# A change to a kernel

A Trainium2 kernel in Tile. Each change is traced through the code before it is run; then its result is given, and at the end why.

## The inputs

From the reference program:

~~~python
D_MODEL = 1024
BATCH = 1
SEQ = 1024
DEPTH = 2
CTX_LEN = 256
GRID_W = 64
N_EVEN = (DEPTH + 1) // 2
N_ODD = DEPTH // 2
A_GROUPS = 4
A_GROUP_DIM = 128
A_WIDTH = A_GROUPS * A_GROUP_DIM
A_CHUNK = 128
B_HEADS = 4
B_HEAD_DIM = 128
B_WIDTH = B_HEADS * B_HEAD_DIM
B_CONV = 3
GDN_CHUNK = 64
AB_SPLITS = (A_WIDTH, 2 * A_WIDTH, 2 * A_WIDTH + 3 * B_WIDTH, 2 * A_WIDTH + 4 * B_WIDTH,
             2 * A_WIDTH + 4 * B_WIDTH + 2 * B_HEADS)
AB_IN = 2 * A_WIDTH + 4 * B_WIDTH + 4 * B_HEADS
AB_MIX = A_WIDTH + B_WIDTH
C_HEADS = 8
C_NOPE = 128
C_ROPE = 64
C_VDIM = 128
C_Q_LORA = 384
C_KV_LORA = 256
C_IN = C_Q_LORA + C_KV_LORA + C_ROPE
Q_BLOCK = 128
ROPE_THETA = 10000.0
D_FF = 2816
FFN_CONV = 3
EPS = 1e-6
kernel_name = 'hybrid_gmlp_gdn_mla_convffn_prefix'
~~~

The reference program's inputs, by name, type and shape:

~~~text
x: float32 [1, 1024, 1024]
c: float32 [1, 1024]
ctx: float32 [1, 256, 1024]
c_ctx: float32 [1024]
ada_w: float32 [2, 1024, 6144]
ada_b: float32 [2, 6144]
norm1_g: float32 [2, 1024]
norm2_g: float32 [2, 1024]
ab_w_in: float32 [1, 1024, 3088]
a_ln_g: float32 [1, 512]
a_ln_b: float32 [1, 512]
a_ws: float32 [1, 4, 128, 128]
a_bs: float32 [1, 4, 128]
b_conv_w: float32 [1, 3, 1536]
b_a_log: float32 [1, 2, 4]
b_dt_bias: float32 [1, 2, 4]
b_norm_g: float32 [1, 128]
ab_w_out: float32 [1, 1024, 1024]
mla_w_in: float32 [1, 1024, 704]
mla_q_norm_g: float32 [1, 384]
mla_kv_norm_g: float32 [1, 256]
mla_w_uq: float32 [1, 384, 1536]
mla_w_ukv: float32 [1, 256, 2048]
mla_w_out: float32 [1, 1024, 1024]
ffn_w_up: float32 [2, 1024, 5632]
ffn_conv_w: float32 [2, 3, 5632]
ffn_w_down: float32 [2, 2816, 1024]
final_g: float32 [1024]
~~~

## The kernel

This version passes the check below. Parts that the changes do not touch are left out, as marked.

~~~python
import math
from contextlib import ExitStack
import concourse.bass as bass
import concourse.tile as tile
from concourse import mybir
F32 = mybir.dt.float32
F32R = mybir.dt.float32r
AF = mybir.ActivationFunctionType
ALU = mybir.AluOpType
AX = mybir.AxisListType
PSUM = bass.MemoryType.PSUM
DRAM = bass.MemoryType.DRAM
P = 128
D = 1024
KD = D // P
SEQ = 1024
CTX = 256
NT = SEQ + CTX
NC = NT // P
# ... lines 20 to 22 left out
NH = 4
CHN = [(0, 256), (256, 512), (768, 512)]
ROUNDS = [[0, 1, 2, 9], [3, 8, 4, 7], [5, 6]]
# ... lines 26 to 28 left out
QLT = 3
KVT = 2
# ... lines 31 to 37 left out
def drain(*gens):
    for g in gens:
        for _ in g:
            pass
def weave(main, fill, n=1, rest=True):
    for _ in main:
        for _ in range(n):
            next(fill, None)
    if rest:
        drain(fill)
# ... lines 48 to 59 left out
        for _ in g:
            yield
class Kern:
    def stream(self, pool, srcs, shape, tag, eng, bufs_raw=2, bufs=2):
        made = {}
        def get(i):
            if i not in made and i < len(srcs):
                made[i] = self.weights(pool, srcs[i], shape, tag, eng, bufs_raw, bufs)
            return made.get(i)
        return get
    def __init__(self, nc, tc, I, out, dbg=None):
        self.nc, self.tc, self.I, self.out, self.dbg = nc, tc, I, out, dbg or {}
# ... lines 72 to 84 left out
    def bank(self, name="b"):
        return self.ps.tile([P, 512], F32, tag="b", name=name)
    def cast(self, eng, dst, src):
        nc = self.nc
        if eng == "act":
            nc.scalar.activation(dst, src, AF.Copy)
        elif eng == "pool":
            nc.gpsimd.tensor_scalar(dst, src, 1.0, 0.0, op0=ALU.mult, op1=ALU.add)
        else:
            nc.vector.tensor_copy(dst, src)
    def split(self, hi, lo, src, eng):
        self.cast(eng, hi, src)
        self.nc.vector.tensor_tensor(lo, src, f(hi), ALU.subtract)
    def mm3(self, ps, ws, xs, first=True, last=True):
# ... lines 99 to 104 left out
    def weights(self, pool, src, shape, tag, eng, bufs_raw=2, bufs=2):
        nc = self.nc
        raw = pool.tile(shape, F32, tag=tag + "r", name=tag + "r", bufs=bufs_raw)
# ... lines 108 to 118 left out
    def rnorm(self, tmp, xs, cn, d, res):
        nc = self.nc
        g = min(4, len(xs))
        ps = self.bank("nsum")
        last = {i % g: i for i in range(len(xs))}
        for i, x in enumerate(xs):
            sq = tmp("sq")[:, :cn]
# ... lines 126 to 141 left out
    def rsqrt(self, r, m, t):
        nc = self.nc
        self.act(t, m, AF.Ln)
        self.act(r, t, AF.Exp, scale=-0.5)
        nc.scalar.activation(t, r, AF.Square)
        nc.vector.scalar_tensor_tensor(out=t, in0=t, scalar=-0.5, in1=m, op0=ALU.mult, op1=ALU.mult)
        nc.vector.scalar_tensor_tensor(out=r, in0=t, scalar=1.5, in1=r, op0=ALU.add, op1=ALU.mult)
    def affine(self, t, k, gs, sh, hi, lo):
        self.nc.scalar.activation(t, t, AF.Identity, scale=gs[:, k:k + 1], bias=sh[:, k:k + 1])
# ... lines 151 to 159 left out
    def ada(self, pool, tag, l, tiles, bufs):
        nc = self.nc
        last, m = None, None
        def finish(u, m):
            ps = self.bank("adat")
            for t in range(4):
                nc.tensor.transpose(ps[:, t * P:(t + 1) * P], m[:, t * P:(t + 1) * P], self.ident)
            md = self.mod[l][:, 4 * u:4 * u + 4, :]
            nc.vector.tensor_reduce(md, ps.rearrange("p (t g r) -> p t r g", t=4, g=4)[:, :, 0:2, :],
                                    axis=AX.X, op=ALU.add)
            nc.vector.tensor_tensor(md, md, bc(self.adab[:, l, 4 * u:4 * u + 4], 2, 2), ALU.add)
# ... lines 171 to 205 left out
    def ffn(self, l, hv, xv, segs, cs, first, g2, G, fill=None, tail=None):
# ... lines 207 to 210 left out
        with ExitStack() as es:
            wp = es.enter_context(tc.tile_pool(name="ffw", bufs=2))
# ... lines 213 to 228 left out
            def up(ci, chunks, pump):
# ... lines 230 to 233 left out
                def group(half, c0, cn):
                    raw, y = raws[half], ys[half]
# ... lines 236 to 264 left out
            def wdown(ci, tag):
                raw = wp.tile([P, D], F32, tag="wur", name="wdr", bufs=3)
# ... lines 267 to 277 left out
            for gi, g in enumerate(groups):
# ... lines 279 to 287 left out
                for ci in g:
                    a = up(ci, first if ci == 0 else cs, pump)
                    if ci == g[-1]:
                        drain(prev)
# ... lines 292 to 296 left out
            if fill is not None:
                drain(fill)
            pend = iter(())
            for c0, cn in cs:
# ... lines 301 to 303 left out
                drain(pend)
                if tail is not None:
                    pend = tail(self.carve(sp, n), c0, cn)
                    next(pend)
            drain(pend)
    def carve(self, sp, n):
        a = sp.tile([P, n], F32, tag="raw", name="ca")
# ... lines 311 to 320 left out
    def conv_taps(self, y, raw, w, segs):
        nc = self.nc
        for s0, sn, _ in segs:
            e = s0 + sn
            nc.vector.scalar_tensor_tensor(out=y[:, s0 + 1:e], in0=raw[:, s0:e - 1], scalar=w[:, 0:1],
                                           in1=y[:, s0 + 1:e], op0=ALU.mult, op1=ALU.add)
            nc.vector.scalar_tensor_tensor(out=y[:, s0:e - 1], in0=raw[:, s0 + 1:e], scalar=w[:, 2:3],
                                           in1=y[:, s0:e - 1], op0=ALU.mult, op1=ALU.add)
    def proj(self, w, hh, hl, c0, cn):
        ps = self.bank("proj")[:, :cn]
# ... lines 331 to 333 left out
    def mixer0(self, l0c, gp):
        nc, tc, I, dr = self.nc, self.tc, self.I, self.dr
# ... lines 336 to 339 left out
        wp = tc.alloc_tile_pool(name="qkvw", bufs=2)
        with tc.tile_pool(name="x0", bufs=1, side="right") as xp:
# ... lines 342 to 344 left out
        get = self.stream(wp, [I["w_t"][ct] for ct in order], [P, KD, P], "wi", "pool", 3)
        kqp = tc.alloc_tile_pool(name="kq", bufs=1, side="right")
        kq = kqp.tile([P, 2, NH, NC, P], F32, name="kq")
        ada = self.ada(wp, "wir", 0, range(16, 48), 3)
        with tc.tile_pool(name="qkvs", bufs=2) as sp:
# ... lines 350 to 367 left out
        with tc.tile_pool(name="gpre", bufs=2) as sp:
            def chunks():
# ... lines 370 to 381 left out
                next(invs[done])
            weave(self.proj_u(get, 12, ug, hh, hl), chunks())
        self.dump("t4", dr["t4"])
        inv = chain(*invs)
        with tc.tile_pool(name="gmv", bufs=2) as sp:
            wv = [sp.tile([P, KD, 512], F32R, name=f"wv{a}", bufs=1) for a in "hl"]
            weave(self.gate(get, 16, range(2), ug, hh, hl), chain(self.spatial_weights(wp, wv), inv), 1, False)
            weave(self.spatial(sp, hh, hl, *wv), inv, 1, False)
        l0c.release()
        self.wo = tc.alloc_tile_pool(name="wo0", bufs=2, side="right")
        self.wo_get = self.stream(self.wo, [I["w_out0"][0, ot] for ot in range(KD)], [P, 4, P], "wo", "pool")
        self.yp = tc.alloc_tile_pool(name="y0", bufs=1, side="right")
        yh = self.yp.tile([P, 4, NT], F32R, name="yah")
        yl = self.yp.tile([P, 4, NT], F32R, name="yal")
        def ya():
            for c0 in range(0, NT, 256):
                t = self.yp.tile([P, 4, 256], F32, tag="yr", name="yr", bufs=2)
                nc.sync.dma_start(t, dr["ya"][:, :, c0:c0 + 256])
                yield
                self.split_y(yh[:, :, c0:c0 + 256], yl[:, :, c0:c0 + 256], t)
# ... lines 402 to 404 left out
        ug.release()
        bp.release()
        wp.release()
# ... lines 408 to 422 stand in the diff
        xs = []
        for c0, cn in CHN:
            x = xp.tile([P, KD, cn], F32, name=f"x0_{c0}")
            nc.sync.dma_start(x, I["x"][:, :, c0:c0 + cn])
            xs.append(x)
        for x, (c0, cn) in zip(xs, CHN):
            res = []
            drain(self.rnorm(tmps, [x[:, k, :] for k in range(KD)], cn, D, res))
            for k in range(KD):
                (nc.gpsimd if k % 3 == 2 else nc.vector).tensor_tensor(x[:, k, :], x[:, k, :], res[0], ALU.mult)
        drain(ada)
        self.consts()
        self.sh1, self.gs1 = self.modv(0, 0), self.gains(0, 1, self.ng[:, 0])
        for x, (c0, cn) in zip(xs, CHN):
            r = 1 if c0 < CTX else 0
            for k in range(KD):
                self.affine(x[:, k, :], k, self.gs1[:, r, :], self.sh1[:, r, :], hh[:, k, c0:c0 + cn],
# ... lines 440 to 446 stand in the diff
                for k in range(KD):
                    q = k % 4
                    nc.tensor.matmul(ps[32 * q:32 * q + 32, :cn], self.wab[:, k, :], f(h[:, k, c0:c0 + cn]),
                                     start=a == 0 and k < 4, stop=a == 1 and k >= 4, tile_position=(0, 32 * q),
                                     skip_group_check=True)
            nc.scalar.copy(abt[:, c0:c0 + cn], ps[:, :cn])
        yield
        ps = self.bank("abt")
        for c in range(NC):
            nc.tensor.matmul(ps[:, c * 16:(c + 1) * 16], abt[:, c * P:(c + 1) * P], self.sel, start=True, stop=True)
        nc.vector.tensor_copy(ab.rearrange("p c r -> p (c r)"), ps[:, :NC * 16])
        yield
    def products(self, get, i, hh, hl, evac):
        for n, (c0, cn) in enumerate(CHN):
            ps = self.proj(get(i), hh, hl, c0, cn)
            if n == 0:
                get(i + 1)
# ... lines 464 to 481 stand in the diff
            get(1)
            raws = [room(), room()]
            for c0, cn in CHN:
                for hd in range(2):
                    self.conv_evac(ct[hd], raws[hd], y[hd])(self.proj(get(hd), hh, hl, c0, cn), c0, cn)
                    yield
            get(2)
            for hd in range(2):
                finish(hd, raws[hd])
        for hd in range(2 if i0 == 0 else 0, NH):
            raw = room()
# ... lines 493 to 499 stand in the diff
            raw, y = [sp.tile([P, NT], F32, tag=t, name=t) for t in ("raw", "y")]
            for i, _ in enumerate(self.products(get, i0 + hd, hh, hl, self.conv_evac(ct, raw, y))):
                if i:
# ... lines 503 to 509 stand in the diff
    def gate(self, get, i0, cts, sp, hh, hl):
        nc = self.nc
        for ct in cts:
            def evac(ps, c0, cn):
                g = sp.tile([P, 512], F32, tag="u", name="gate")[:, :cn]
                self.act(g, ps, AF.Silu)
                nc.gpsimd.tensor_scalar(g, g, self.bng[:, 0:1], 0.0, op0=ALU.mult, op1=ALU.add)
                nc.sync.dma_start(self.dr["sg"][:, ct, c0:c0 + cn], g)
# ... lines 518 to 557 stand in the diff
            ps = self.bank("tt")
            for c in range(cc):
                nc.tensor.transpose(ps[:, c * P:(c + 1) * P], src[:, ci + c, :], self.ident)
            t = pool.tile([P, 4, P], F32, tag="tok", name="tok")[:, :cc, :]
            nc.scalar.copy(t.rearrange("p c i -> p (c i)"), ps[:, :cc * P])
            nc.sync.dma_start(dst[ci:ci + cc, :, hd, :].rearrange("c p d -> p c d"), t)
            yield
    def gates(self, sp, gp, ab):
        nc, tc, I = self.nc, self.tc, self.I
        room = lambda name, shape: sp.tile(shape, F32, name=name, tag=name, bufs=1)
        z = room("z", [P, NC, 8])
        nz = room("nz", [P, NC, 8])
        nc.vector.tensor_tensor(z, ab[:, :, 0:8], bc(self.gpar[:, 1, :], 1, NC), ALU.add)
# ... lines 571 to 575 left out
        nc.vector.tensor_tensor(z, z, nz, ALU.add)
        ea = room("ea", [P, 8])
        self.act(ea, self.gpar[:, 0, :], AF.Exp)
        la = room("la", [P, NC, 8])
        nc.vector.scalar_tensor_tensor(out=la, in0=z, scalar=-1.0, in1=bc(ea, 1, NC), op0=ALU.mult, op1=ALU.mult)
        self.beta = gp.tile([P, NC, 8], F32, name="beta")
# ... lines 582 to 594 left out
        ps = self.bank("cum")
# ... lines 596 to 612 left out
        ps = self.bank("gct")
# ... lines 614 to 617 left out
    def gdn_load(self, sp, c):
# ... lines 619 to 621 left out
        kq = sp.tile([P, 2, NH, P], F32, tag="kqc", name="kqc")
        nc.sync.dma_start(kq, self.dr["t4"][c, :, 0:2])
        return rb, kq
    def gdn_chunk(self, sp, c, rb, kq):
        nc, dr = self.nc, self.dr
        pss = []
        for h2 in range(2):
            ps = self.bank("gs")
            for j in range(2):
                h = 2 * h2 + j
                nc.tensor.matmul(ps[:, j * 256:(j + 1) * 256], kq[:, 0, h, :], kq[:, :, h, :], start=True, stop=True)
            pss.append(ps.rearrange("p (h a i) -> p h a i", h=2, a=2))
        dec = sp.tile([P, 8, P], F32, tag="dec", name="dec")
        na = sp.tile([P, 2, 2, 4, P], F32, tag="na", name="na")
# ... lines 636 to 639 left out
        nc.gpsimd.tensor_tensor(dec[:, 4:], dec[:, 4:], bc(self.mask[1], 1, 4), ALU.add)
        self.act(dec, dec, AF.Exp)
        for d in range(2):
            for h2 in range(2):
                i0 = 4 * d + 2 * h2
                nc.vector.tensor_tensor(na[:, d, 1, 2 * h2:2 * h2 + 2, :], pss[h2][:, :, 1, :], dec[:, i0:i0 + 2, :],
                                        ALU.mult)
            for h in range(4):
                i = 4 * d + h
                nc.vector.scalar_tensor_tensor(out=na[:, d, 0, h, :], in0=pss[h // 2][:, h % 2, 0, :],
                                               scalar=self.beta[:, c, i:i + 1], in1=dec[:, i, :],
                                               op0=ALU.mult, op1=ALU.mult)
        nc.sync.dma_start(dr["na"][c], na)
# ... lines 653 to 667 stand in the diff
        tmp = bp.tile([P, 256 + 16], F32, name="tmp", tag="tmp")
        nc.sync.dma_start(x[:npart], self.I["eye32"][:npart])
        self.cast("pool", nt[:half], nb[:half])
        self.cast("pool", nt[half:npart], nb[half:npart].rearrange("p m c -> p c m"))
        yield
        for j in range(31):
            ni, ncol = 31 - j, j + 1
            t = tmp[:npart, :ni * ncol].rearrange("p (i c) -> p i c", i=ni)
            nc.vector.tensor_tensor(t, bc(nt[:npart, j, j + 1:], 2, ncol), bc(x[:npart, j, :ncol], 1, ni), ALU.mult)
            nc.vector.tensor_tensor(x[:npart, j + 1:, :ncol], x[:npart, j + 1:, :ncol], t, ALU.subtract)
            if j % 4 == 3:
# ... lines 679 to 694 stand in the diff
            def evac(ps, c0, cn):
                u = sp.tile([P, 512], F32, tag="u", name="u")[:, :cn]
                nc.scalar.copy(u, ps)
                nc.sync.dma_start(self.dr["u"][:, ct, c0:c0 + cn], u)
            yield from self.products(get, i0 + ct, hh, hl, evac)
    def spatial(self, sp, hh, hl, wv, wl):
        nc, I, dr = self.nc, self.I, self.dr
        ps = self.bank("lnb")
# ... lines 703 to 706 left out
        nc.vector.tensor_tensor(bias, ps.rearrange("p (g i) -> p g i", g=4), bias, ALU.add)
        def tail(c, v):
# ... lines 709 to 713 left out
            nc.vector.tensor_scalar(rs, mv[:, 1:2], EPS, None, op0=ALU.add)
            nc.gpsimd.tensor_tensor(rs, rs, self.mhalf, ALU.pow)
            nc.vector.tensor_scalar(v, v, mv[:, 0:1], rs, op0=ALU.subtract, op1=ALU.mult)
        def mix(c, v, u):
            ps = self.bank("mix")
# ... lines 719 to 728 left out
        for c in range(NC):
# ... lines 730 to 733 left out
            self.mm3(ps, [(hh[:, k, t0:t0 + P], hl[:, k, t0:t0 + P]) for k in range(KD)],
                     [(wv[:, k, :], wl[:, k, :]) for k in range(KD)])
# ... lines 736 to 745 left out
    def gdn_scan(self, o):
        nc, tc, dr = self.nc, self.tc, self.dr
# ... lines 748 to 750 left out
        for i in range(2):
            e = gp.tile([P, 8, P], F32, name=f"E{i}")
            d1 = gp.tile([P, 4, 64], F32, name=f"D1{i}")
# ... lines 754 to 757 left out
        chunk = lambda d, s: s if d == 0 else ((1 - s) if s < 2 else 11 - s)
        hsl = [slice(0, 4), slice(4, 8)]
        T = {}
# ... lines 761 to 782 stand in the diff
        def prep(s):
            t = T[s]
# ... lines 785 to 790 stand in the diff
            for name, sc in (("ke", self.egc), ("kd", self.ekd)):
                for i in range(8):
                    nc.gpsimd.tensor_scalar(t[name][:, i, :], t4[:, i // 4, 1, i % 4, :], sc[:, cs[i // 4], i:i + 1], 0.0,
                                            op0=ALU.mult, op1=ALU.add)
            yield
            for d in range(2):
                next(mg)
                nc.vector.tensor_tensor(t["qg"][:, hsl[d], :], t["rb"][:, hsl[d], :], t4[:, d, 0], ALU.mult)
                yield
            drain(mg)
            yield
            for d in range(2):
                ps = self.bank("wt")
                for h in range(4):
                    i = 4 * d + h
                    nc.tensor.matmul(ps[:, h * P:(h + 1) * P], t["ke"][:, i, :], t["E"][:, i, :], start=True, stop=True)
                nc.scalar.activation(t["wt"][:, hsl[d], :].rearrange("p h i -> p (h i)"), ps, AF.Copy, scale=-1.0)
            yield
        drain(prep(0))
        S, outs = None, iter(())
        for s in range(NC):
            t = T.pop(s)
            cs, E, t4 = t["cs"], t["E"], t["t4"]
            nxt = prep(s + 1) if s + 1 < NC else iter(())
            vn = sp.tile([P, 8, P], F32, tag="vn", name="vn", bufs=1)
            Sn = sp.tile([P, 8, P], F32, tag="S", name="S")
            for d in range(2):
                ps = self.bank("vn")
                for h in range(4):
                    i = 4 * d + h
                    nc.tensor.matmul(ps[:, h * P:(h + 1) * P], E[:, i, :], t4[:, d, 2, h, :], start=True, stop=s == 0)
                    if s > 0:
                        nc.tensor.matmul(ps[:, h * P:(h + 1) * P], t["wt"][:, i, :], S[:, i, :], start=False, stop=True)
                nc.vector.tensor_tensor(vn[:, hsl[d], :], ps.rearrange("p (h i) -> p h i", h=4),
                                        bc(self.beta[:, cs[d], hsl[d]], 2, P), ALU.mult)
                if d == 0:
                    drain(outs)
                next(nxt, None)
            for d in range(2):
                ps = self.bank("su")
                for h in range(4):
                    i = 4 * d + h
                    hs = slice(h * P, (h + 1) * P)
                    nc.tensor.matmul(ps[:, hs], t["kd"][:, i, :], vn[:, i, :], start=True, stop=True)
                if s == 0:
                    nc.vector.tensor_copy(Sn[:, hsl[d], :].rearrange("p h i -> p (h i)"), ps)
                elif s + 1 < NC:
                    for h in range(4):
                        i = 4 * d + h
# ... lines 840 to 847 stand in the diff
                c = cs[d]
                ps = self.bank("oo")
                for h in range(4):
# ... lines 851 to 855 left out
                if any(chunk(1 - d, q) == c for q in range(s)):
                    nc.vector.tensor_tensor(o[:, :, c, :], pv, o[:, :, c, :], ALU.add)
                    done.append(c)
                else:
                    nc.scalar.activation(o[:, :, c, :], pv, AF.Copy)
                next(nxt, None)
            if s + 2 < NC:
                loads(s + 2)
            outs = self.gdn_out(sp, o, done)
            next(outs, None)
            S = Sn
        yield
        drain(outs)
# ... lines 869 to 871 left out
    def merge(self, sp, t):
        nc = self.nc
        E, D1, d2, nm = t["E"], t["D1"], t["d2"], t["nm"]
        mm = lambda ps, l, r: nc.tensor.matmul(ps, l, r, start=True, stop=True, skip_group_check=True)
        sl = lambda b, n=32: slice(n * b, n * b + n)
        v = lambda ap: ap.rearrange("p (a b) -> p a b", a=4)
        p0 = sp.tile([P, 2, 4, 32], F32, tag="p0", name="p0", bufs=1)
        pairs = [(0, True, 0, 1), (1, True, 3, 2), (0, False, 2, 3), (1, False, 1, 0)]
        for d, full, a, b in pairs:
# ... lines 881 to 887 stand in the diff
        yield
        for d, full, a, b in pairs:
            ps = self.bank("pa")
            A, B, hs = sl(a), sl(b), slice(4 * d, 4 * d + 4)
            for h in range(4):
                pp, ee = p0[B, 1 - full, h, :], E[B, 4 * d + h, B]
                mm(ps[A, sl(h)], pp, ee)
                if full:
                    mm(ps[B, sl(h)], ee, pp)
            nc.vector.tensor_scalar(E[A, hs, B], v(ps[A, :P]), -1.0, None, op0=ALU.mult)
            if full:
                nc.scalar.activation(D1[B, :, sl(a % 2)], v(ps[B, :P]), AF.Copy, scale=-1.0)
        yield
        p1 = sp.tile([P, 4, 64], F32, tag="p1", name="p1", bufs=1)
        for d in range(2):
            A, B = sl(d, 64), sl(1 - d, 64)
            ps = self.bank("pa")
            for h in range(4):
                mm(ps[B, sl(h, 64)], nm[A, d, h, B], D1[A, h, :])
            eng = nc.vector.tensor_copy if d else nc.scalar.copy
            eng(p1[B], v(ps[B, :256]))
        yield
        for d in range(2):
            A, B, hs = sl(d, 64), sl(1 - d, 64), slice(4 * d, 4 * d + 4)
            ps = self.bank("pa")
# ... lines 913 to 918 left out
    def gdn_out(self, sp, o, chunks):
# ... lines 920 to 922 left out
        for c in chunks:
            sq = sp.tile([P, 512], F32, tag="osq", name="osq")
# ... lines 925 to 929 left out
        for c, sq, sg in sqs:
# ... lines 931 to 940 left out
        for ot in range(KD):
# ... lines 942 to 954 left out
    def mla_in(self, hh, hl, ckh, ckl, krh, krl, cqh, cql):
        nc, tc, I = self.nc, self.tc, self.I
        with ExitStack() as es:
            rp = es.enter_context(tc.tile_pool(name="r1", bufs=1))
            wp = es.enter_context(tc.tile_pool(name="w1", bufs=2))
# ... lines 960 to 964 left out
            pend = iter(())
            get(0)
            get(1)
            for c0, cn in CHN:
                for t in range(KVT):
                    nc.scalar.copy(ckr[:, t, c0:c0 + cn], self.proj(get(t), hh, hl, c0, cn))
                drain(pend)
                pend = self.sub_norm(tmps, [ckr[:, t, c0:c0 + cn] for t in range(KVT)], cn, 256, self.kvg,
                                     lambda t, c0=c0, cn=cn: (ckh[:, t, c0:c0 + cn], ckl[:, t, c0:c0 + cn]))
                next(pend)
            for t in range(QLT):
                for i, (c0, cn) in enumerate(LAT):
# ... lines 977 to 979 left out
                    drain(pend)
                    if t == QLT - 1:
                        pend = self.sub_norm(tmps, [cqr[:, k, c0:c0 + cn] for k in range(QLT)], cn, 384, self.qg_,
                                             lambda k, c0=c0, cn=cn: (cqh[:, k, c0:c0 + cn], cql[:, k, c0:c0 + cn]))
                        next(pend)
            for c0, cn in CHN:
                ps = self.proj(get(5), hh, hl, c0, cn)
                drain(pend)
                src = ps
                if c0 >= CTX:
                    src = sp.tile([P, 512], F32, tag="kr", name="kr")
# ... lines 991 to 1010 left out
    def queries(self, cqh, cql):
        nc, tc, I, dr = self.nc, self.tc, self.I, self.dr
        with ExitStack() as es:
            wp = es.enter_context(tc.tile_pool(name="wuq", bufs=2))
# ... lines 1015 to 1017 left out
            for i, t in enumerate(order):
                wh, wl = get(i)
                for c0, cn in LAT:
# ... lines 1021 to 1027 left out
                    src = ps
                    if t >= 8:
                        src = sp.tile([P, 512], F32, tag="qr", name="qr", bufs=1)
# ... lines 1031 to 1042 left out
    def attention(self, ckh, ckl, krh, krl, o, fq, release):
        nc, tc, I, dr = self.nc, self.tc, self.I, self.dr
        NK = NT // P
        NQ = SEQ // P
        wp = tc.alloc_tile_pool(name="wat", bufs=1, side="right")
        kp = tc.alloc_tile_pool(name="kat", bufs=2, side="right")
        hd = {}
# ... lines 1050 to 1086 left out
        sp = tc.alloc_tile_pool(name="sat", bufs=2, side="right")
# ... lines 1088 to 1129 left out
        for h in range(AH):
            nxt = iter(())
            if h + 1 < AH:
                qs_[h + 1] = query(h + 1)
                nxt = prep(h + 1)
# ... lines 1135 to 1147 left out
            drain(nxt)
# ... lines 1149 to 1153 left out
    def out1(self, o, xa, g1, hA, gs2, sh2):
        nc, tc, I = self.nc, self.tc, self.I
        with ExitStack() as es:
            yp = es.enter_context(tc.tile_pool(name="y1", bufs=1))
            wp = es.enter_context(tc.tile_pool(name="wo1", bufs=2))
            np_ = es.enter_context(tc.tile_pool(name="n2", bufs=1))
            yh = yp.tile([P, KD, SEQ], F32R, name="oh")
            yl = yp.tile([P, KD, SEQ], F32R, name="ol")
            get = self.stream(wp, [I["w_out1"][ot] for ot in range(KD)] * 2, [P, KD, P], "wi", "pool")
            get(0)
            pend = iter(())
# ... lines 1165 to 1168 left out
            for c0, cn in LAT:
# ... lines 1170 to 1178 left out
                if c0 == 0:
                    pend = self.mod_h(self.temps(np_, nsq=2, nr=1, nt=1), [xa[:, k, :cn] for k in range(KD)], cn,
                                      gs2[:, 0, :], sh2[:, 0, :], lambda k: (hA[0][:, k, :], hA[1][:, k, :]))
            drain(pend)
    def run(self):
        nc, tc, I = self.nc, self.tc, self.I
        with ExitStack() as es:
            self.ps = es.enter_context(tc.tile_pool(name="ps", bufs=8, space=PSUM))
            self.dp = es.enter_context(tc.tile_pool(name="dram", bufs=1, space=DRAM))
            cp = self.cp = es.enter_context(tc.tile_pool(name="const", bufs=1))
            l0c = tc.alloc_tile_pool(name="l0c", bufs=1, side="right")
            def const(name, shape, pool=cp, src=None):
                t = pool.tile(shape, F32, name=name + "_c")
                nc.sync.dma_start(t, I[name] if src is None else src)
                return t
            cc = const("cc", [P, KD, 2])
            self.cst = cp.tile([P, KD, 32], F32, name="cst32")
            nc.vector.memset(self.cst, 0.0)
            self.act(self.cst[:, :, 0:2], cc, AF.Silu)
            cst = const("cst", [P, 2, P], src=I["cst"][:, 0:2])
            self.ident, self.ones = cst[:, 0, :], cst[:, 1, :]
            self.mhalf = cp.tile([P, 1], F32, name="mhalf")
            nc.vector.memset(self.mhalf, -0.5)
            self.adab = const("ada_b", [P, 2, 48])
            self.ng = ng = const("norm_g", [P, 5, KD])
# ... lines 1204 to 1210 stand in the diff
            cst2 = l0c.tile([P, 5, P], F32, name="cst2")
            self.tri = [cst2[:, 0, :], cst2[:, 1, :]]
            self.mask = [cst2[:, 2, :], cst2[:, 3, :]]
            self.sel = cst2[:, 4, :16]
            self.wab = l0c.tile([P, KD, 32], F32, name="wab")
            self.bconv = l0c.tile([P, 12, 3], F32, name="bconv")
# ... lines 1217 to 1225 left out
            def consts():
                for t, src in ((self.bconv, I["b_conv"]), (self.bng, I["b_norm_g"]), (cst2, I["cst"][:, 2:7]),
                               (self.wab, I["w_ab"]), (self.gpar, I["gpar"].partition_broadcast(P)),
                               (self.fconv, I["f_conv"]), (self.kvg, I["kv_g"]), (self.qg_, I["q_g"]),
                               (self.wst, I["a_ws"]), (self.bsb, I["a_bs"].partition_broadcast(P)),
                               (self.lng, I["a_ln_g"]), (self.lnb, I["a_ln_b"].partition_broadcast(P))):
                    nc.sync.dma_start(t, src)
            self.consts = consts
            cseg, lseg = (0, CTX, 1), (CTX, SEQ, 0)
# ... lines 1235 to 1237 left out
            xa = xap.tile([P, KD, NT], F32, name="xa")
            op = tc.alloc_tile_pool(name="yb", bufs=1)
            o = op.tile([P, NH, NC, P], F32, name="o")
            yb = o.rearrange("p h c i -> p h (c i)")
            scan = self.gdn_scan(o)
            def loads():
# ... lines 1244 to 1249 stand in the diff
            weave(self.out0(self.wo_get, [(c0, yah[:, :, c0:c0 + cn], yal[:, :, c0:c0 + cn]) for c0, cn in CHN], xa, g1), ld)
            self.yp.release()
            self.wo.release()
            def half1(pool):
                def get(c0, cn):
                    yh = pool.tile([P, 4, cn], F32R, name=f"ybh{c0}", tag=f"ybh{cn}", bufs=512 // cn)
                    yl = pool.tile([P, 4, cn], F32R, name=f"ybl{c0}", tag=f"ybl{cn}", bufs=512 // cn)
# ... lines 1257 to 1268 stand in the diff
                drain(self.out0(get, [y], xa, g1))
                drain(scan)
            self.dump("yb", yb)
            CHB = [(0, 256), (512, 512), (256, 256), (1024, 256)]
            hp = tc.alloc_tile_pool(name="h", bufs=1, side="right")
            hh = hp.tile([P, KD, NT], F32R, name="hh1")
            hl = hp.tile([P, KD, NT], F32R, name="hl1")
            hv = lambda k, c0, cn: (hh[:, k, c0:c0 + cn], hl[:, k, c0:c0 + cn])
            xv = lambda k, c0, cn: xa[:, k, c0:c0 + cn]
            def norm(tmp, c0, cn, gs, sh):
                r = 1 if c0 < CTX else 0
                return self.mod_h(tmp, [xv(k, c0, cn) for k in range(KD)], cn, gs[:, r, :], sh[:, r, :],
                                  lambda k: hv(k, c0, cn))
            with ExitStack() as es2:
                yp = es2.enter_context(tc.tile_pool(name="y0b", bufs=1))
# ... lines 1284 to 1290 stand in the diff
            op.release()
            self.dump("x0", xa[:, :, CTX:])
            self.dump("c0", xa[:, :, :CTX])
            m1 = {}
            def ada1():
                yield from self.ada(self.ffw, "wur", 1, range(48), 3)
                m1.update(sh1=self.modv(1, 0), gs1=self.gains(1, 1, ng[:, 2]), g1=self.modv(1, 2), sh2=self.modv(1, 3),
                          gs2=self.gains(1, 4, ng[:, 3]), g2=self.modv(1, 5))
            def tail0(tmp, c0, cn):
                yield from norm(tmp, c0, cn, m1["gs1"], m1["sh1"])
                if c0 >= CTX:
                    nc.sync.dma_start(dr["xt"][:, :, c0 - CTX:c0 - CTX + cn], xa[:, :, c0:c0 + cn])
            self.ffn(0, hv, xv, [cseg, lseg], CHN, CHB, g2, 1, ada1(), tail0)
            self.dump("x1", xa[:, :, CTX:])
            self.dump("c1", xa[:, :, :CTX])
# ... lines 1306 to 1308 left out
            ckh = ckp.tile([P, KVT, NT], F32R, name="ckh")
            ckl = ckp.tile([P, KVT, NT], F32R, name="ckl")
            krh = ckp.tile([P, NT], F32R, name="krh")
            krl = ckp.tile([P, NT], F32R, name="krl")
            cqp = tc.alloc_tile_pool(name="cq", bufs=1)
            cqh = cqp.tile([P, QLT, SEQ], F32R, name="cqh")
            cql = cqp.tile([P, QLT, SEQ], F32R, name="cql")
# ... lines 1316 to 1334 left out
            with tc.tile_pool(name="n3", bufs=1) as np_:
                drain(self.mod_h(self.temps(np_), [xa[:, k, 512:] for k in range(KD)], 512, gs2[:, 0, :], sh2[:, 0, :],
# ... lines 1337 to 1364 left out
    o["w_t"] = _tiles(np, np.concatenate([w[:, 1024:3072], w[:, :1024]], axis=1), KD)
# ... lines 1366 to 1376 left out
    o["w_out0"] = np.stack([_tiles(np, i["ab_w_out"][0][h * 512:(h + 1) * 512], 4) for h in range(2)])
# ... lines 1378 to 1419 left out
~~~

## The check

Each version is built for the chip and then run in the instruction-level simulator with its race detector on. The run must end, and the outputs must be finite and agree with the reference within bounds. A version can fail by a data race, a semaphore race, a deadlock, NaN or inf, wrong values, a read of memory that it has not written, or a refusal by the build. The simulator fills memory that was never written with NaN and refuses most reads of bytes that still belong to an earlier tile. Tile gives a tile its slot at its first write; tiles of one tag take their slots in the order in which the code first writes them, while other ready work may be reordered; a deadlock over slots is found when the kernel is built.

## Change 1, to the kernel above

~~~diff
--- before.py
+++ after.py
@@ -408,15 +408,6 @@
         hp.release()
         self.dump("ya", dr["ya"])
         return yh, yl
-    def split_y(self, yh, yl, src):
-        for k in range(4):
-            self.split(yh[:, k, :], yl[:, k, :], src[:, k, :], "act")
-    def spatial_weights(self, wp, wv):
-        for t in range(4):
-            raw = wp.tile([P, KD, P], F32, tag="wir", name="wvr", bufs=3)
-            self.nc.sync.dma_start(raw, self.I["w_t"][20 + t])
-            self.split(wv[0][:, :, t * P:(t + 1) * P], wv[1][:, :, t * P:(t + 1) * P], raw, "act")
-            yield
     def norm0(self, xp, hh, hl, ada):
         nc, I = self.nc, self.I
         tmps = self.temps(xp)
@@ -440,7 +431,7 @@
                             hl[:, k, c0:c0 + cn])
     def alphabeta(self, sp, hh, hl, ab):
         nc = self.nc
-        abt = sp.tile([P, NT], F32, tag="abt", name="abt", bufs=1)
+        abt = sp.tile([P, NT], F32, tag="sq", name="abt", bufs=1)
         for c0, cn in CHN:
             ps = self.bank("ab")
             for a, h in enumerate((hh, hl)):
@@ -464,18 +455,17 @@
             evac(ps, c0, cn)
             yield
     def conv_evac(self, ct, raw, y):
-        def evac(ps, c0, cn):
-            self.nc.scalar.activation(raw[:, c0:c0 + cn], ps, AF.Copy)
-            self.nc.scalar.activation(y[:, c0:c0 + cn], ps, AF.Copy, scale=self.bconv[:, ct, 1:2])
-        return evac
+        return lambda ps, c0, cn: self.nc.scalar.copy(raw[:, c0:c0 + cn], ps)
+    def conv_centre(self, ct, raw, y):
+        self.nc.gpsimd.tensor_scalar(y, raw, self.bconv[:, ct, 1:2], 0.0, op0=ALU.mult, op1=ALU.add)
+        self.conv_taps(y, raw, self.bconv[:, ct, :], [(0, CTX, 1), (CTX, SEQ, 0)])
     def qk(self, get, i0, sp, hh, hl, kq):
-        segs = [(0, CTX, 1), (CTX, SEQ, 0)]
         typ = 1 if i0 == 0 else 0
         y = [kq[:, 1 - typ, hd].rearrange("p c i -> p (c i)") for hd in range(NH)]
         ct = [NH * typ + hd for hd in range(NH)]
         room = lambda: sp.tile([P, NT], F32, tag="raw", name="raw")
         def finish(hd, raw):
-            self.conv_taps(y[hd], raw, self.bconv[:, ct[hd], :], segs)
+            self.conv_centre(ct[hd], raw, y[hd])
             self.act(y[hd], y[hd], AF.Silu)
         if i0 == 0:
             get(0)
@@ -493,7 +483,6 @@
             yield from self.products(get, i0 + hd, hh, hl, self.conv_evac(ct[hd], raw, y[hd]))
             finish(hd, raw)
     def vtiles(self, get, i0, sp, hh, hl):
-        segs = [(0, CTX, 1), (CTX, SEQ, 0)]
         tok = iter(())
         for hd in range(NH):
             ct = 2 * NH + hd
@@ -503,7 +492,7 @@
                     next(tok, None)
                 yield
             drain(tok)
-            self.conv_taps(y, raw, self.bconv[:, ct, :], segs)
+            self.conv_centre(ct, raw, y)
             self.act(y, y, AF.Silu)
             tok = self.to_tok(sp, y.rearrange("p (c i) -> p c i", c=NC), self.dr["t4"][:, :, 3], hd)
         drain(tok)
@@ -518,40 +507,46 @@
             yield from self.products(get, i0 + ct, hh, hl, evac)
     def l2norm(self, sp, kq, typ):
         nc, dr = self.nc, self.dr
-        def finish(hd, ci, cc, sq):
-            n = cc * P
-            src = kq[:, 1 - typ, hd, ci:ci + cc, :].rearrange("p c i -> p (c i)")
-            ps = self.bank("l2")[:, :n]
-            nc.tensor.matmul(ps, self.ones, sq, start=True, stop=True)
-            m = sp.tile([P, 512], F32, tag="l2m", name="l2m", bufs=1)[:, :n]
-            r = sp.tile([P, 512], F32, tag="l2r", name="l2r", bufs=1)[:, :n]
+        def length(hd):
+            src = kq[:, 1 - typ, hd].rearrange("p c i -> p (c i)")
+            sq = sp.tile([P, NT], F32, tag="sq", name="sq", bufs=1)
+            nc.scalar.activation(sq, src, AF.Square)
+            yield
+            ps = self.bank("l2")[:, :NC]
+            for c in range(NC):
+                nc.tensor.matmul(ps[:, c:c + 1], sq[:, c * P:(c + 1) * P], self.ones[:, :1], start=True, stop=True)
+            m, r, t = [sp.tile([P, NC], F32, tag="l2" + a, name="l2" + a) for a in "mrt"]
             sc = float(P) if typ == 0 else 1.0
             nc.vector.tensor_scalar(m, ps, sc, EPS * sc, op0=ALU.mult, op1=ALU.add)
-            self.rsqrt(r, m, sq)
-            nc.gpsimd.tensor_tensor(src, src, r, ALU.mult)
-            if ci == 8:
-                nc.sync.dma_start(dr["t4"][:, :, 1 - typ, hd, :].rearrange("c p i -> p c i"), kq[:, 1 - typ, hd])
-        pend, tok = None, iter(())
-        for hd in range(NH):
-            for ci, cc in ((0, 4), (4, 4), (8, 2)):
-                sq = sp.tile([P, 512], F32, tag="sq", name="sq")[:, :cc * P]
-                src = kq[:, 1 - typ, hd, ci:ci + cc, :].rearrange("p c i -> p (c i)")
-                nc.scalar.activation(sq, src, AF.Square)
+            self.rsqrt(r, m, t)
+            yield
+            pend = None
+            for ci, cc in ((0, 4), (4, 4), (8, 2), (None, 0)):
                 if pend is not None:
-                    finish(*pend)
-                    if ci > 0:
-                        next(tok, None)
-                    if pend[1] == 8 and typ == 1:
-                        drain(tok)
-                        tok = self.to_tok(sp, kq[:, 0, pend[0]], dr["t4"][:, :, 2], pend[0])
-                pend = (hd, ci, cc, sq)
+                    p0, pc, dg = pend
+                    ps = self.bank("l2r")[:, :pc * P]
+                    nc.tensor.matmul(ps, self.ones, dg[:, :pc * P], start=True, stop=True)
+                    x = kq[:, 1 - typ, hd, p0:p0 + pc, :].rearrange("p c i -> p (c i)")
+                    nc.vector.tensor_tensor(x, x, ps, ALU.mult)
+                if cc:
+                    dg = sp.tile([P, 4 * P], F32, tag="dg", name="dg")
+                    for c in range(cc):
+                        nc.gpsimd.tensor_scalar(dg[:, c * P:(c + 1) * P], self.ident, r[:, ci + c:ci + c + 1], 0.0,
+                                                op0=ALU.mult, op1=ALU.add)
+                    pend = (ci, cc, dg)
+                    yield
+            nc.sync.dma_start(dr["t4"][:, :, 1 - typ, hd, :].rearrange("c p i -> p c i"), kq[:, 1 - typ, hd])
+            if typ == 1:
                 yield
-        finish(*pend)
-        drain(tok)
-        if typ == 1:
-            yield
-            yield
-            yield from self.to_tok(sp, kq[:, 0, NH - 1], dr["t4"][:, :, 2], NH - 1)
+                yield from self.to_tok(sp, kq[:, 0, hd], dr["t4"][:, :, 2], hd)
+        gs = [length(hd) for hd in range(NH)]
+        n = 5 if typ == 0 else 9
+        lag = 3
+        for i in range(n + lag * (NH - 1)):
+            for hd in range(NH):
+                if 0 <= i - lag * hd:
+                    next(gs[hd], None)
+            yield
     def to_tok(self, pool, src, dst, hd):
         nc = self.nc
         for ci, cc in ((0, 4), (4, 4), (8, 2)):
@@ -653,15 +648,17 @@
     def gdn_inv(self, bp, r):
         nc, dr = self.nc, self.dr
         chunks = ROUNDS[r]
-        half = 16 * len(chunks)
+        nb4 = 4 * len(chunks)
+        half = NH * nb4
         npart = 2 * half
         nb = bp.tile([P, 32, 32], F32, name=f"nb{r}")
         for d in range(2):
             for i, c in enumerate(chunks):
-                for b in range(4):
-                    p0 = d * half + i * 16 + b * 4
-                    bs = slice(32 * b, 32 * b + 32)
-                    nc.sync.dma_start(nb[p0:p0 + 4], dr["na"][c, bs, d, 0, :, bs].rearrange("j n i -> n j i"))
+                for n in range(NH):
+                    p0 = d * half + n * nb4 + 4 * i
+                    src = dr["na"][c, :, d, 0, n]
+                    src = bass.AP(tensor=src.tensor, offset=src.offset, ap=[[32 * src.ap[0][0] + 32, 4], [src.ap[0][0], 32], [1, 32]])
+                    nc.sync.dma_start(nb[p0:p0 + 4], src)
         yield
         nt = bp.tile([P, 32, 32], F32, name="nt", tag="nt")
         x = bp.tile([P, 32, 32], F32, name="xb", tag="xb")
@@ -679,16 +676,26 @@
                 yield
         self.cast("pool", nb[:npart], x[:npart].rearrange("p m c -> p c m"))
         for d in range(2):
-            sl = slice(d * half, d * half + half)
-            nc.sync.dma_start(dr["dinv"][r, sl], (x if d == 0 else nb)[sl])
-            nc.sync.dma_start(dr["einv"][r, sl], (nb if d == 0 else x)[sl])
+            for name, src in (("dinv", (x, nb)[d]), ("einv", (nb, x)[d])):
+                for n in range(NH):
+                    p0 = d * half + n * nb4
+                    nc.sync.dma_start(dr[name][r, d, :nb4, :, n, :], src[p0:p0 + nb4])
         yield
     @staticmethod
-    def block(t, c, d, b):
+    def block(t, c, d):
         for r, rd in enumerate(ROUNDS):
             if c in rd:
-                p0 = d * 16 * len(rd) + rd.index(c) * 16 + b * 4
-                return t[r, p0:p0 + 4].rearrange("n m c -> m n c")
+                i = 4 * rd.index(c)
+                return t[r, d, i:i + 4].rearrange("b m n c -> (b m) n c")
+    def split_y(self, yh, yl, src):
+        for k in range(4):
+            self.split(yh[:, k, :], yl[:, k, :], src[:, k, :], "act")
+    def spatial_weights(self, wp, wv):
+        for t in range(4):
+            raw = wp.tile([P, KD, P], F32, tag="wir", name="wvr", bufs=3)
+            self.nc.sync.dma_start(raw, self.I["w_t"][20 + t])
+            self.split(wv[0][:, :, t * P:(t + 1) * P], wv[1][:, :, t * P:(t + 1) * P], raw, "act")
+            yield
     def proj_u(self, get, i0, sp, hh, hl):
         nc = self.nc
         for ct in range(4):
@@ -761,22 +768,18 @@
         def loads(s):
             t = T[s] = dict(E=Es[s % 2], D1=D1s[s % 2], cs=[chunk(0, s), chunk(1, s)])
             for name, shape in (("nm", [P, 2, 4, P]), ("at", [P, 2, 4, P]), ("t4", [P, 2, 3, 4, P]), ("rb", [P, 8, P]),
-                                ("d2", [P, 4, 32])):
+                                ("ei", [P, 8, 32]), ("d2", [P, 2, 4, 32])):
                 t[name] = lp.tile(shape, F32, tag=name, name=name)
             for d in range(2):
                 c = t["cs"][d]
-                for b in range(4):
-                    bs = slice(32 * b, 32 * b + 32)
-                    nc.sync.dma_start(t["E"][bs, hsl[d], bs], self.block(dr["einv"], c, d, b))
-                    if b // 2 == d:
-                        nc.sync.dma_start(t["D1"][bs, :, 32 * (b % 2):32 * (b % 2) + 32], self.block(dr["dinv"], c, d, b))
-                b = 2 - d
-                nc.sync.dma_start(t["d2"][32 * b:32 * b + 32], self.block(dr["dinv"], c, d, b))
+                nc.sync.dma_start(t["ei"][:, hsl[d]], self.block(dr["einv"], c, d))
+                nc.sync.dma_start(t["d2"][:, d], self.block(dr["dinv"], c, d))
                 nc.sync.dma_start(t["nm"][:, d], dr["na"][c, :, d, 0])
                 nc.sync.dma_start(t["t4"][:, d], dr["t4"][c, :, 1:4])
                 nc.sync.dma_start(t["rb"][:, hsl[d], :], self.gcd[c * 8 + 4 * d:c * 8 + 4 * d + 4, :].partition_broadcast(P))
                 nc.sync.dma_start(t["at"][:, d], dr["na"][c, :, d, 1])
         loads(0)
+        yield
         loads(1)
         yield
         sp = tc.alloc_tile_pool(name="scan", bufs=2)
@@ -785,6 +788,13 @@
             cs, t4 = t["cs"], t["t4"]
             for name, b in (("ke", 1), ("kd", 2), ("qg", 2), ("wt", 1)):
                 t[name] = sp.tile([P, 8, P], F32, tag=name, name=name, bufs=b)
+            for d in range(2):
+                for b in range(4):
+                    bs = slice(32 * b, 32 * b + 32)
+                    self.cast("pool", t["E"][bs, hsl[d], bs], t["ei"][bs, hsl[d]])
+                    if b // 2 == d:
+                        nc.scalar.copy(t["D1"][bs, :, 32 * (b % 2):32 * (b % 2) + 32], t["d2"][bs, d])
+            yield
             mg = self.merge(sp, t)
             next(mg)
             self.act(t["rb"], t["rb"], AF.Exp)
@@ -840,8 +850,10 @@
                         nc.vector.scalar_tensor_tensor(out=Sn[:, i, :], in0=S[:, i, :],
                                                        scalar=self.ge[:, cs[d], i:i + 1], in1=ps[:, h * P:(h + 1) * P],
                                                        op0=ALU.mult, op1=ALU.add)
-                if s + 2 == NC:
-                    yield
+                if d == 0:
+                    next(nxt, None)
+            if s + 2 == NC:
+                yield
             next(nxt, None)
             done = []
             for d in range(2):
@@ -881,7 +893,7 @@
             ps = self.bank("pa")
             A, B = sl(a), sl(b)
             for h in range(4):
-                dd = D1[A, h, sl(a % 2)] if full else d2[A, h, :]
+                dd = D1[A, h, sl(a % 2)] if full else d2[A, d, h, :]
                 mm(ps[B, sl(h)], nm[A, d, h, B], dd)
             eng = nc.vector.tensor_copy if full else nc.scalar.copy
             eng(p0[B, 1 - full], v(ps[B, :P]))
@@ -1204,7 +1216,7 @@
             self.mod = [cp.tile([P, 48, 2], F32, name=f"mod{l}") for l in range(2)]
             dt = lambda name, shape: self.dp.tile(shape, F32, name=name)
             dr = self.dr = dict(t4=dt("t4", [NC, P, 4, NH, P]), na=dt("na", [NC, P, 2, 2, 4, P]),
-                                dinv=dt("dinv", [len(ROUNDS), P, 32, 32]), einv=dt("einv", [len(ROUNDS), P, 32, 32]),
+                                dinv=dt("dinv", [len(ROUNDS), 2, 16, 32, NH, 32]), einv=dt("einv", [len(ROUNDS), 2, 16, 32, NH, 32]),
                                 sg=dt("sg", [P, 4, NT]), u=dt("u", [P, 4, NT]), ya=dt("ya", [P, 4, NT]),
                                 xt=dt("xtd", [P, KD, SEQ]), qn=dt("qn", [AH, P, 2, SEQ]), qr=dt("qrd", [AH, P, SEQ]))
             self.gcd = dt("gcd", [NC * 8, P])
@@ -1244,6 +1256,11 @@
                 for c0, cn in CHN:
                     nc.sync.dma_start(xa[:, :, c0:c0 + cn], I["x"][:, :, c0:c0 + cn])
                     yield
+                for _ in range(6):
+                    yield
+                next(scan)
+                for _ in range(6):
+                    yield
                 next(scan)
             ld = loads()
             next(ld)
@@ -1257,12 +1274,13 @@
                     self.split_y(yh, yl, yb[:, :, c0:c0 + cn])
                     return c0, yh, yl
                 return get
-            wout = lambda pool: self.stream(pool, [I["w_out0"][1, ot] for ot in range(KD)] * 2, [P, 4, P], "wo", "pool")
+            wout = lambda pool, raw: self.stream(pool, [I["w_out0"][1, ot] for ot in range(KD)] * 2, [P, 4, P], "wo", "pool",
+                                                 raw)
             next(scan)
             with ExitStack() as es2:
                 yp = es2.enter_context(tc.tile_pool(name="y0a", bufs=1, side="right"))
                 wp = es2.enter_context(tc.tile_pool(name="wo0a", bufs=2, side="right"))
-                get = wout(wp)
+                get = wout(wp, 1)
                 get(0)
                 y = half1(yp)(0, CTX)
                 next(scan)
@@ -1284,7 +1302,7 @@
                 wp = es2.enter_context(tc.tile_pool(name="wo0b", bufs=2))
                 np_ = es2.enter_context(tc.tile_pool(name="n0b", bufs=1))
                 tmps = self.temps(np_, nsq=3, nr=1, nt=2)
-                get, y = wout(wp), half1(yp)
+                get, y = wout(wp, 2), half1(yp)
                 weave(self.out0(get, [y(512, 512)], xa, g1), norm(tmps, 0, CTX, gs2, sh2))
                 weave(self.out0(lambda i: get(KD + i), [y(256, 256), y(1024, 256)], xa, g1), norm(tmps, 512, 512, gs2, sh2))
                 drain(norm(tmps, 256, 256, gs2, sh2), norm(tmps, 1024, 256, gs2, sh2))
~~~

### Trace

1. Hunks in order.
 - `split_y` and `spatial_weights` move with unchanged bodies.
 - `abt` takes tag "sq" with `bufs=1`.
 - `conv_evac` only copies `raw`. The new `conv_centre` writes `y` on gpsimd and then calls `conv_taps`. `qk` and `vtiles` use it.
 - `l2norm` becomes four `length` generators with tags sq, l2m, l2r, l2t and dg, banks "l2" and "l2r", and driver constants `n` and `lag`.
 - `gdn_inv` reorders the partitions of `nb`, reads `na` by a hand-built pattern, and writes `dinv`/`einv` in a 6-D layout. `block` reads that layout.
 - `loads` fills new tiles `ei` and a larger `d2`. `prep` copies them into `E` and `D1` and gains a yield.
 - The scan moves its yields and one extra `next(nxt, None)` appears. `merge` indexes `d2[A, d, h, :]`.
 - The DRAM shapes change, the loader `ld` steps `scan` twice, and `wout` takes a raw buffer count.

2. `conv_centre`: is `y` written before the taps add to it? `nc.gpsimd.tensor_scalar(y, raw, ...)` covers all 1280 columns. `raw` is filled by three copies over (0,256), (256,512) and (768,512), which make 1280. gpsimd reads SBUF only and the PSUM read stays on ScalarE, as the Trainium skill's PSUM page requires. The centre and the taps follow in traced order, and Tile orders the overlapping accesses. This closes.

3. `abt` on "sq": the shape is [P, NT] in both uses, so the slot size matches. The order relative to `l2norm` lies in lines 350 to 367, which are left out. Nothing printed shows a cycle: the readers of `abt` take only `abt` and `self.sel` as inputs.

4. `l2norm` arithmetic. `nc.tensor.matmul(ps[:, c:c + 1], sq[:, c * P:(c + 1) * P], self.ones[:, :1], start=True, stop=True)` puts token sums on partitions, one column per chunk. Each start clears only has_written bits, not data, so columns 0 to 9 survive. `dg` is the identity scaled by `r` per partition, and ones.T @ dg gives r[j] on every partition. The VectorE multiply has one PSUM input. The values are right wherever the steps run.

5. Do the generators run to their end? For typ 0 the nexts of one head are:
 - k=0: Square, yield.
 - k=1: sums and `rsqrt`, yield.
 - k=2: trip (0,4), `pend` is None, `dg` built, yield.
 - k=3: trip (4,4) multiplies chunks 0-3, builds `dg`, yields.
 - k=4: trip (8,2) multiplies chunks 4-7, builds `dg`, yields.
 - k=5: trip (None,0) multiplies chunks 8-9, has no yield because `if cc:` is false, and then runs `nc.sync.dma_start(dr["t4"][:, :, 1 - typ, hd, :]...)`.
 So a typ 0 head needs six nexts.

6. The driver is `n = 5 if typ == 0 else 9`, `lag = 3`, `for i in range(n + lag * (NH - 1))`. For typ 0 that is range(14), i = 0..13. Head hd is stepped when i - 3*hd >= 0.
 - Head 0 reaches k=5 at i=5.
 - Head 1 reaches k=5 at i=8.
 - Head 2 reaches k=5 at i=11.
 - Head 3 starts at i=9 and at i=13 has k=4; k=5 would need i=14.
 Head 3 therefore stops at the yield inside trip (8,2). `gs` is local, so no caller can advance it further.

7. Does typ 1 have the same gap? Its yields are five, then one after the DMA (k=5), then three in `to_tok` (k=6,7,8). With n=9 the range is 18, and head 3 at i=17 has k=8, which runs the last `to_tok` DMA. Typ 1 is complete, so the gap is in typ 0 alone.

8. Who else writes `t4[:, :, 1, 3, :]`? Printed writers are `length` (indices 0 and 1), `to_tok` with index 2 for keys, and `vtiles` with index 3. The removed code wrote index 1-typ at `ci == 8` and called `finish(*pend)` after its loop, which served the last head. No replacement for that call covers head 3 of q. The DRAM tile `t4` keeps that region unwritten for all ten chunks.

9. Readers: `gdn_load` does `nc.sync.dma_start(kq, self.dr["t4"][c, :, 0:2])`, and `gdn_chunk` multiplies `kq[:, 0, h, :]` by `kq[:, :, h, :]`. For h=3 the second half is the unwritten q, filled with NaN. The product enters `na[:, d, 1, 3]` for each d. In the scan, `t4[:, d, 0]` multiplies into `qg` for head 3.

10. `gdn_inv`: `na` rows step 2*2*4*128 = 2048, so the first step is 65568, a diagonal block each time. Four blocks of 32x32 land at p0 = d*half + n*nb4 + 4*i. For four chunks nb4=16 and half=64, so the last start is 64+48+12 = 124. The store sends partitions n*nb4.. to [r, d, :nb4, :, n, :]. `block` takes rows 4*index..+4, and (b m) merges since 32*128 = 4096. Values agree.

11. Scan: `prep` now has six yields, and step s calls next twice in vn, once in su, once after, and twice in oo, also six, so `wt` is written before the next step. The scan yields four times (two loads, one at s=8, one at the end), and the callers make four nexts before the drain. `d2[A, d, h, :]` picks block 2 for d=0 and block 1 for d=1, as the old `b = 2 - d` did. `E` is rewritten in `prep(s+1)` after step s-1's reads. Closed.

12. Space: `ei` and the larger `d2` add 1.5 KiB per buffer set, and `wout(wp, 1)` gives 2 KiB back. The total cannot be formed from the printed lines.

13. Weighing: the missing sixth step of q head 3 holds on every schedule, and no other printed place fails. The build has no visible reason to refuse, since `t4` is partly written. The unwritten DRAM holds NaN and the DMA reads it, so the expected first sign is NaN on the way to the output. A report as a read of unwritten memory is the nearest alternative.

Verdict before the run: it produces NaN or inf (chance of passing: 4 in 100).

### Result

The version produced NaN or inf.

~~~text
NonfiniteError: t4_81 has 16384 nan elements, 12.5%
~~~

## Trying a fix

Steps 5, 6 and 8 found this fault. `gdn_load` reads `t4[c, :, 0:2]`, which is 128 x 2 x 4 x 128 = 131072 elements; 16384 of them, 12.5%, are one 128 x 128 head of eight, matching the unwritten q head 3.

~~~diff
--- before.py
+++ after.py
@@ -541,5 +541,5 @@
                 yield from self.to_tok(sp, kq[:, 0, hd], dr["t4"][:, :, 2], hd)
         gs = [length(hd) for hd in range(NH)]
-        n = 5 if typ == 0 else 9
+        n = 6 if typ == 0 else 9
         lag = 3
         for i in range(n + lag * (NH - 1)):
~~~

With 6 the range is 15, so head 3 gets its sixth step at i = 14: the last two chunks are multiplied and the store of q head 3 is issued. Typ 1 keeps its nine steps. The driver yields once more for typ 0, and its caller stands in lines left out; a fixed count of steps there could still cut the tail, but the callers likely drain it. The build was already past allocation, and values in the new layouts agree on paper. Chance of passing: 93 in 100.

The patched version passed the check.

The pass confirms that q head 3 now reaches its store and that the check finds no second fault behind it; the patched version was not run on a chip. The patch cures the fault and gives up no part of the change: `lag = 3` and the staggered heads stay. That the caller drains the driver was a guess at left-out lines; the pass shows only that the caller steps the typ 0 driver far enough to reach i = 14. The code shows no other place to mend.

## Why change 1 failed

The rule comes from the code: a generator runs only as far as its `next` calls take it, so work after its last yield needs one call more than there are yields. Before the change, `l2norm` was one generator whose own body held the closing `finish(*pend)`, with no inner step count to fall short.

A chip would be harmed (not run): head 3's q would be whatever that DRAM held.

The trace in hindsight. Step 6 decided it, with the count of step 5; steps 8 and 9 followed the unwritten region to its load. Step 7's count holds too: nine calls take head 3 of typ 1 through its last store, and the patched version passes with that `9` unchanged.

Step 3 left the order around `abt` open because lines 350 to 367 are left out, and step 12 formed no space total. The patched version keeps both edits, so the build and the simulator accept them. No second fault showed.

To carry over. When work is split into generators stepped by a fixed count, count the `next` calls that each generator gets, the last one above all, and check that they reach any work after its final yield.
